# A change to a kernel

A Trainium2 kernel in Tile. Each change is traced through the code before it is run; then its result is given, and at the end why.

## The inputs

From the reference program:

~~~python
D_MODEL = 1024
BATCH = 1
SEQ = 256
DEPTH = 2
N_MIXERS = 2
HEAD_DIM = 64
FOX_HEADS = D_MODEL // HEAD_DIM
DIL_HEADS = D_MODEL // HEAD_DIM
DIL_CONFIGS = ((128, 1), (512, 4), (2048, 16))
N_DIL_GROUPS = len(DIL_CONFIGS)
ROPE_THETA = 500000.0
ROPE_DIM = HEAD_DIM // 4
D_FF = 2816
Q_BLOCK = 128
EPS = 1e-6
MACARON_WEIGHT = 0.5
N_SUBLAYERS = 3
N_FOX_LAYERS = (DEPTH + 1) // 2
N_DIL_LAYERS = DEPTH // 2
FOX_IN = 3 * FOX_HEADS * HEAD_DIM + FOX_HEADS
DIL_IN = N_DIL_GROUPS * 3 * DIL_HEADS * HEAD_DIM
kernel_name = "hybrid_fox_dilated_macaron_adaln"
_drawn_inputs = setup_inputs
def setup_inputs(seed: int = 0) -> dict:
    key = jax.random.key(seed)
    ks = jax.random.split(key, 20)
    D = D_MODEL
    nrm = jax.random.normal
    x = nrm(ks[0], (BATCH, SEQ, D), jnp.float32)
    c = nrm(ks[1], (BATCH, D), jnp.float32)
    offs = jax.random.randint(ks[2], (BATCH, 1), 0, 4096, dtype=jnp.int32)
    positions = (offs + jnp.arange(SEQ, dtype=jnp.int32)[None, :]).astype(jnp.int32)
    mod_w = nrm(ks[3], (DEPTH, D, N_SUBLAYERS * 3 * D), jnp.float32) * (0.5 * D ** -0.5)
    mod_b = nrm(ks[4], (DEPTH, N_SUBLAYERS * 3 * D), jnp.float32) * 0.01
    norm_g = 1.0 + 0.02 * nrm(ks[5], (DEPTH, N_SUBLAYERS, D), jnp.float32)
    ffn_w_gate = nrm(ks[6], (DEPTH, 2, D, D_FF), jnp.float32) * D ** -0.5
    ffn_w_up = nrm(ks[7], (DEPTH, 2, D, D_FF), jnp.float32) * D ** -0.5
    ffn_w_down = nrm(ks[8], (DEPTH, 2, D_FF, D), jnp.float32) * D_FF ** -0.5
    fox_w_in = nrm(ks[9], (N_FOX_LAYERS, D, FOX_IN), jnp.float32) * D ** -0.5
    fox_b_f = jax.random.uniform(ks[10], (N_FOX_LAYERS, FOX_HEADS), jnp.float32, 1.0, 6.0)
    fox_q_g = 1.0 + 0.02 * nrm(ks[11], (N_FOX_LAYERS, HEAD_DIM), jnp.float32)
    fox_k_g = 1.0 + 0.02 * nrm(ks[12], (N_FOX_LAYERS, HEAD_DIM), jnp.float32)
    fox_w_out = nrm(ks[13], (N_FOX_LAYERS, FOX_HEADS * HEAD_DIM, D), jnp.float32) * (FOX_HEADS * HEAD_DIM) ** -0.5
    dil_w_in = nrm(ks[14], (N_DIL_LAYERS, D, DIL_IN), jnp.float32) * D ** -0.5
    dil_q_g = 1.0 + 0.02 * nrm(ks[15], (N_DIL_LAYERS, N_DIL_GROUPS, HEAD_DIM), jnp.float32)
    dil_k_g = 1.0 + 0.02 * nrm(ks[16], (N_DIL_LAYERS, N_DIL_GROUPS, HEAD_DIM), jnp.float32)
    dil_w_out = nrm(ks[17], (N_DIL_LAYERS, DIL_HEADS * HEAD_DIM, D), jnp.float32) * (DIL_HEADS * HEAD_DIM) ** -0.5
    return {"x": x, "c": c, "positions": positions, "mod_w": mod_w, "mod_b": mod_b,
            "norm_g": norm_g, "ffn_w_gate": ffn_w_gate, "ffn_w_up": ffn_w_up,
            "ffn_w_down": ffn_w_down, "fox_w_in": fox_w_in, "fox_b_f": fox_b_f,
            "fox_q_g": fox_q_g, "fox_k_g": fox_k_g, "fox_w_out": fox_w_out,
            "dil_w_in": dil_w_in, "dil_q_g": dil_q_g, "dil_k_g": dil_k_g, "dil_w_out": dil_w_out}
def setup_inputs(seed=0):
    import zlib
    import numpy as np
    out = dict(_drawn_inputs(seed))
    spreads = {}
    factors = {'mod_b': 5.295,
     'norm_g': 8.0,
     'fox_q_g': 8.0,
     'fox_k_g': 8.0,
     'dil_q_g': 8.0,
     'dil_k_g': 8.0}
    for name, (base, spread) in spreads.items():
        noise = np.random.default_rng([zlib.crc32(name.encode()), seed]).standard_normal(out[name].shape)
        drawn = base * np.exp(spread * noise) if base else spread * noise
        out[name] = __import__('jax').numpy.asarray(drawn.astype(out[name].dtype))
    for name, factor in factors.items():
        out[name] = (out[name] * factor).astype(out[name].dtype)
    return out
~~~

## The kernel

This version passes the check below. Parts that the changes do not touch are left out, as marked.

~~~python
import heapq
from collections import deque
from contextlib import ExitStack
import concourse.bass as bass
import concourse.tile as tile
from concourse import mybir
from concourse._compat import with_exitstack
F32 = mybir.dt.float32
F32R = mybir.dt.float32r
I32 = mybir.dt.int32
BF16 = mybir.dt.bfloat16
AF = mybir.ActivationFunctionType
OP = mybir.AluOpType
AX = mybir.AxisListType
P = 128
D = 1024
S = 256
NT = S // P
KT = D // P
DFF = 2816
NF = DFF // P
H = 16
HD = 64
HG = 4
ROPE = 8
lo8, hi8 = slice(0, ROPE), slice(ROPE, 2 * ROPE)
OPEN_PE = 0
OPEN_GROUPS = (2, 2, 2, 1, 1)
OPEN_HEAD = 4
# ... lines 30 to 44 stand in the diff
LAG = 4
FIRST = 4
TURN1 = 3
PUMP_FFN = 50
PUMP_FOX = 32
PUMP_DIL = 70
MOD_DELAY = 4
ACT_DELAY = 3
NORM_FOX = 5
NORM_DIL = 9
RAWS = 4
AHEAD = 6
MAN = 0
RI_DELAY = 1
SLACK = 50000.0
AT_LEAST = 2
BEHIND = 2
SLIP = 1000.0
REL = 1
QUIET0 = 5
QUIET1 = 0
QUIETM = 8
HEAD_GAP = 2
MODS_A = ((0, 0, 2), (0, 1, 0), (0, 1, 1))
MODS_FOX = ((0, 1, 2), (0, 2, 0), (0, 2, 1))
MODS_B = ((0, 2, 2), (1, 0, 0), (1, 0, 1))
MODS_B2 = ((1, 0, 2), (1, 1, 0), (1, 1, 1))
MODS_DIL = ((1, 1, 2), (1, 2, 0), (1, 2, 1))
MODS_C = ((1, 2, 2),)
NG = H // HG
CUM = P
GW = HG * HD
DIL = ((128, 1), (512, 4), (2048, 16))
ND = len(DIL)
EPS = 1e-6
NEG = -1.0e30
BIG = 3.0e38
MAGIC = 12582912.0
# ... lines 83 to 88 left out
def trunk_kernel(ctx, tc, x_in, c_in, positions, mod_w, mod_b, norm_g, w_gate, w_up, w_down,
# ... lines 90 to 92 left out
    const = ctx.enter_context(tc.tile_pool(name="const", bufs=1))
    main = ctx.enter_context(tc.tile_pool(name="main", bufs=1))
# ... lines 95 to 97 left out
    ps = ctx.enter_context(tc.tile_pool(name="ps", bufs=1, space=bass.MemoryType.PSUM))
# ... lines 99 to 131 left out
    def block_bank():
        return ps.tile([P, 2, S], F32, tag="bank", bufs=8, name="block_bank")
    def bank4():
        return ps.tile([P, 4, P], F32, tag="bank", bufs=8, name="bank4")
# ... lines 136 to 158 left out
    ident = const.tile([P, P], F32, name="ident")
    nc.gpsimd.memset(ident, 0.0)
    nc.gpsimd.affine_select(out=ident, in_=ident, compare_op=OP.not_equal, fill=1.0, base=0,
                            pattern=[[-1, P]], channel_multiplier=1)
    ones = const.tile([P, P], F32R, name="ones")
    nc.gpsimd.memset(ones.bitcast(F32), 1.0)
    mhalf = const.tile([P, 8], F32, name="mhalf")
    nc.gpsimd.memset(mhalf, -0.5)
    x = []
    for t in range(NT):
        x.append(main.tile([P, D], F32, tag=f"x{t}", name=f"x{t}"))
    hTh = main.tile([P, NT, KT, P], F32R, name="hTh")
    hTl = main.tile([P, NT, KT, P], F32R, name="hTl")
    ccols = const.tile([P, 1, KT], F32, name="ccols")
    gbcol = const.tile([P, 3, KT], F32, name="gbcol")
    ccol, (g00, shift_b, scale_b) = ccols[:, 0, :], (gbcol[:, i, :] for i in range(3))
    quiet = [0, 0]
    class Weights:
        def __init__(self):
            self.plan, self.raws, self.parts, self.stamps = [], [], [], []
            self.loaded = self.hi = self.lo = self.used = self.live = 0
            self.started = False
        def load(self):
            if self.loaded < len(self.plan):
# ... lines 183 to 186 left out
                self.raws.append(raw)
# ... lines 188 to 192 left out
        def split_hi(self):
# ... lines 194 to 196 left out
            act.copy(wh, self.raws[self.hi])
            self.parts.append((wh, wl))
            self.stamps.append(now[0])
            self.hi += 1
            self.live += 1
        def split_lo(self):
            wh, wl = self.parts[self.lo]
            dve.tensor_sub(wl, self.raws[self.lo], wh.bitcast(F32))
# ... lines 205 to 227 left out
    class Mods:
        def __init__(self, order):
            self.steps = [(v, k) for v in order for k in range(KT)]
            self.loaded, self.done, self.open = 0, 0, 0
            self.raws, self.biases, self.dst = deque(), deque(), {}
# ... lines 233 to 244 left out
        def load(self):
            if self.loaded < len(self.steps):
# ... lines 247 to 250 left out
                self.raws.append(raw)
                self.loaded += 1
        def run(self):
            v, k = self.steps[self.done]
            l, s, j = v
            if k == 0:
                assert not self.open
                self.open += 1
                self.acc = main.tile([P, D], F32, tag="acc", bufs=1, name="acc")
            acc, raw = self.acc, self.raws.popleft()
            dve.scalar_tensor_tensor(acc, raw, ccol[:, k:k + 1], self.bias_tile if k == 0 else acc,
                                           op0=OP.mult, op1=OP.add)
# ... lines 263 to 273 left out
        def finish(self, v, acc):
            def hi():
# ... lines 276 to 280 left out
                act.copy(ah, acc)
                at(1, lambda: lo(ah, al))
            def lo(ah, al):
                dve.tensor_sub(al, acc, ah.bitcast(F32))
                for h in range(2):
                    sl = slice(h * 512, (h + 1) * 512)
                    at(MOD_DELAY, lambda sl=sl, h=h: spread(sl, ah[:, sl], al[:, sl], h))
            def spread(sl, ah, al, h):
                dst = mods[v]
                bp = bank()
                pe.matmul(bp, ones, ah, start=True, stop=False)
                pe.matmul(bp, ones, al, start=False, stop=True)
                if v[2] == 1:
                    dve.scalar_tensor_tensor(dst[:, sl], bp, 1.0, dst[:, sl], op0=OP.add, op1=OP.mult)
                elif v[2] == 2 and v[1] != 1:
                    act.activation(dst[:, sl], bp, AF.Copy, scale=0.5)
                else:
                    act.copy(dst[:, sl], bp)
# ... lines 299 to 320 left out
    def mm_blocks(o, k, wh, wl, first, last):
        for i in range(4):
            blk, out_i = slice(i * P, (i + 1) * P), o[i // 2][:, i % 2]
# ... lines 324 to 330 left out
    def square(t, h, ss):
        junk = main.tile([P, 512], BF16, tag="junk", bufs=2, name="junk")
        act.activation(junk, x[t][:, h * 512:(h + 1) * 512], AF.Square, scale=1.0 / 32.0,
                             accum_out=ss[:, h:h + 1])
    def rms_scale(ss):
        ms = main.tile([P, 1], F32, tag="msq", bufs=4, name="msq")
        dve.scalar_tensor_tensor(ms, ss[:, 0:1], EPS, ss[:, 1:2], op0=OP.add, op1=OP.add)
# ... lines 338 to 340 left out
    class Boundary:
# ... lines 342 to 347 left out
        def half(self, h):
            return slice(h * 512, (h + 1) * 512)
# ... lines 350 to 352 left out
        def add(self, h):
            t, sl = self.t, self.half(h)
            dve.tensor_add(x[t][:, sl], x[t][:, sl], self.g[h])
            if self.last:
                dst = out[0].rearrange("(j r) d -> r j d", r=NT)[t] if n_sub > 3 else out[0, t * P:(t + 1) * P, :]
                nc.sync.dma_start(dst[:, sl], x[t][:, sl])
            else:
                square(t, h, self.ss)
        def gain(self, h):
# ... lines 362 to 367 left out
        def scale(self, h):
            if not self.last:
                dve.scalar_tensor_tensor(self.u[h], self.u[h], self.rs, mods[self.next + (0,)][:, self.half(h)],
                                               op0=OP.mult, op1=OP.add)
        def turn(self, h, low=True):
            if self.last:
                return
            t, tp, ks = self.t, bank4(), slice(h * 4, (h + 1) * 4)
            for k in range(4):
                pe.transpose(tp[:, k, :], self.u[h][:, k * P:(k + 1) * P], ident)
            act.copy(hTh[:, t, ks, :], tp)
            self.low = lambda: dve.tensor_sub(hTl[:, t, ks, :], tp, hTh[:, t, ks, :].bitcast(F32))
            if low:
                self.low()
    def two_tiles(n, n_first, products, pump):
# ... lines 383 to 389 left out
        for i in range(n):
            ready.append(weights.need())
# ... lines 392 to 398 left out
    def plan_out(n_k, src):
        for k in range(n_k):
            weights.plan.append(([D], lambda raw, k=k: [(raw, src[k * P:(k + 1) * P, :])]))
    def out_phase(n_k, ah, al, l, s, pump, ready=None):
        ys = [[bank() for _ in range(2)] for _ in range(NT)]
        def products(k, w, t, halves=(0, 1)):
            while ready is not None and (k, t) not in ready:
                tick()
            for h in halves:
                sl = slice(h * 512, (h + 1) * 512)
# ... lines 409 to 413 left out
        def last_units(t, h):
            for i in range(LAG):
                if len(ws) <= i:
                    ws.append(weights.need())
# ... lines 418 to 424 left out
        b0.add(0)
        b0.gain(0)
# ... lines 427 to 429 left out
        b0.add(1)
        b0.gain(1)
        b0.root()
        b0.scale(0)
        b0.scale(1)
# ... lines 435 to 437 left out
        at(3, lambda: b1.add(0))
# ... lines 439 to 443 left out
        b1.add(1)
        b1.gain(0)
        b1.root()
        b0.last or b0.low()
        b1.gain(1)
        b1.scale(0)
        b1.scale(1)
        at(TURN1, lambda: b1.turn(0))
        at(TURN1 + 1, lambda: b1.turn(1))
    def plan_ffn(l, i, opened):
# ... lines 454 to 456 left out
        def tail():
            for u in range(KT // 2):
                weights.plan.append(([2, 512], lambda raw, u=u: [(raw[:, :, 0:256], rows(wg, u, 2560, 256)),
# ... lines 460 to 462 left out
        for c, (c0, src) in enumerate((c0, src) for c0 in range(0, 2560, 512) for src in (wg, wu)):
            if c >= opened:
                for u in range(KT // 2):
                    weights.plan.append(([2, 512], lambda raw, u=u, c0=c0, src=src: [(raw, rows(src, u, c0, 512))]))
# ... lines 467 to 469 left out
    def ffn(l, i, s, pool, n_first, new_mods, permute=False, opening=None):
# ... lines 471 to 496 left out
        def evacuate(dh, dl, src):
            act.copy(dh, src)
# ... lines 499 to 503 left out
        def combine_lead(t, sg, up):
            dve.tensor_mul(sg[:, 0:256], sg[:, 0:256], up)
            def turn():
                tp = bank4()
                for b in range(2):
                    pe.transpose(tp[:, b, :], sg[:, b * P:(b + 1) * P], ident)
                ks = slice(NF - 2, NF)
                if permute:
                    half = P // NT
                    src = tp[:, 0:2, :].rearrange("p b (j r) -> p r b j", r=NT)
                    dh, dl = (a[:, :, ks, t * half:(t + 1) * half] for a in (aTh, aTl))
                else:
                    src = tp[:, 0:2, :]
                    dh, dl = (a[:, t, ks, :] for a in (aTh, aTl))
# ... lines 518 to 538 left out
    def open_trunk(wg, wu, pool):
# ... lines 540 to 550 left out
        def columns(rows, n, cols):
            cps = bank()
            pe.transpose(cps[:, 0:n * KT], rows, ident[0:n * KT, 0:n * KT])
            dve.tensor_copy(cols.rearrange("p a k -> p (a k)"), cps[:, 0:n * KT])
# ... lines 555 to 558 left out
        for n in OPEN_GROUPS:
            groups.append((k0, n))
            k0 += n
        raws, ws = {}, {}
        uses = {}
        def normalize(t):
# ... lines 565 to 568 left out
            def half(h):
                xn = main.tile([P, 512], F32, tag="u", bufs=3, name="u")
                dve.tensor_scalar(xn, x[t][:, h * 512:(h + 1) * 512], rs, None, op0=OP.mult)
                tp = bank4()
                for k in range(4):
                    pe.transpose(tp[:, k, :], xn[:, k * P:(k + 1) * P], ident)
                act.copy(xT[:, t, h * 4:(h + 1) * 4, :], tp)
            return [lambda: half(0), lambda: half(1)]
        def load_mod(q, rows):
            k0, n = groups[q]
            for k in range(rows.start, rows.stop, 2):
                raw = pool.tile([P, 2, 2, 2 * P], F32, tag="oraw", bufs=8, name="oraw")
                for i in range(2):
                    one = raw[:, i, :, 0:n * P]
                    nc.sync.dma_start(one, dram(mod_w, (k + i) * P * 9 * D + k0 * P, [[9 * D, P], [D, 2], [1, n * P]]))
                    raws[q, k + i] = one
        def load_weights(q):
            k0, n = groups[q]
            for k in range(k0, k0 + n):
                rows = slice(k * P, (k + 1) * P)
                raw = rawp.tile([P, 2, 512], F32, tag="raw", bufs=RAWS, name="raw")
                nc.sync.dma_start(raw[:, 0], wg[rows, 0:512])
                nc.sync.dma_start(raw[:, 1], wu[rows, 0:512])
                ws[0, k] = raw
                if k % 2 == 0:
                    raw = rawp.tile([P, 2, 512], F32, tag="raw", bufs=RAWS, name="raw")
                    nc.sync.dma_start(raw, wg[k * P:(k + 2) * P, 512:1024].rearrange("(k p) n -> p k n", p=P))
                    ws[1, k] = raw
        def split(key):
            raw = ws[key]
            wh = wp.tile([P, 2, 512], F32R, tag="wh", name="wh")
            wl = wp.tile([P, 2, 512], F32R, tag="wl", name="wl")
            act.copy(wh, raw)
            dve.tensor_sub(wl, raw, wh.bitcast(F32))
            ws[key] = wh, wl
            uses[key] = 2
            weights.live += 1
        accs = {}
# ... lines 607 to 617 stand in the diff
        def modulate(q, between, meanwhile):
# ... lines 619 to 625 stand in the diff
                        pe.matmul(cp[:, n * j + i:n * j + i + 1], a[:, j, i * P:(i + 1) * P], c,
                                         start=m == 0, stop=m == len(terms) - 1)
            between()
            ks = slice(k0, k0 + n)
            sb = pool.tile([P, 2, 2], F32, tag="sb", bufs=4, name="sb")
            dve.scalar_tensor_tensor(sb[:, 1, 0:n], cp[:, n:2 * n], 1.0, scale_b[:, ks], op0=OP.add, op1=OP.add)
            dve.tensor_mul(sb[:, 1, 0:n], sb[:, 1, 0:n], g00[:, ks])
            dve.tensor_add(sb[:, 0, 0:n], cp[:, 0:n], shift_b[:, ks])
            hk = pool.tile([P, NT, 2, P], F32, tag="hk", bufs=2, name="hk")
            for i in range(n):
                dve.tensor_scalar(hk[:, :, i, :], xT[:, :, k0 + i], sb[:, 1, i:i + 1], sb[:, 0, i:i + 1],
                                        op0=OP.mult, op1=OP.add)
            for t in range(NT):
                opened[0] = act.copy(hTh[:, t, ks, :], hk[:, t, 0:n])
            meanwhile()
            for t in range(NT):
                opened[1] = dve.tensor_sub(hTl[:, t, ks, :], hk[:, t, 0:n], hTh[:, t, ks, :].bitcast(F32))
        def pieces(q):
            k0, n = groups[q]
            ks = range(k0, k0 + n)
            return [(0, k, i, i) for k in ks for i in range(2)] + [(1, k - k % 2, k % 2, 2) for k in ks]
        def products(piece):
            w, wk, i, o = piece
            wh, wl = ws[w, wk]
            k = wk + (i if w else 0)
            mm_blocks(outs[o], k, wh[:, i], wl[:, i], k == 0, k == KT - 1)
            uses[w, wk] -= 1
            if not uses[w, wk]:
                weights.release()
            tick()
        def keys(q):
            k0, n = groups[q]
            return [kw for k in range(k0, k0 + n) for kw in ([(0, k), (1, k)] if k % 2 == 0 else [(0, k)])]
        nq = len(groups)
        head, rest = range(0, OPEN_HEAD), range(OPEN_HEAD, KT - OPEN_PE)
        load_mod(0, range(KT))
        load_weights(0)
        halves = normalize(0) + normalize(1)
# ... lines 664 to 666 left out
        for q in range(nq):
            todo = keys(q)
# ... lines 669 to 681 left out
                split(todo.pop(0))
            if q + 1 < nq:
                reduce(q + 1, range(OPEN_MEAN, OPEN_HEAD))
            else:
                weights.start()
            for piece in backlog:
                products(piece)
            todo = pieces(q)
            cut = len(todo) if q == nq - 1 else max(0, len(todo) - OPEN_HOLD)
            for piece in todo[:cut]:
                products(piece)
            backlog = todo[cut:]
        return outs
    def causal(ap, nblk, base):
        nc.gpsimd.affine_select(out=ap, in_=ap, compare_op=OP.is_ge, fill=NEG, base=base,
                                pattern=[[-1, nblk * P]], channel_multiplier=1)
    def head_norm(o, pool, then):
        sq = pool.tile([P, 8, HD], F32, tag="sq", bufs=1, name="sq")
        act.activation(sq.rearrange("p a b -> p (a b)"), o, AF.Square, scale=0.125)
        ms = pool.tile([P, 8], F32, tag="hms", bufs=3, name="hms")
        dve.tensor_reduce(ms, sq, axis=AX.X, op=OP.add)
        nc.gpsimd.tensor_scalar(ms, ms, EPS, None, op0=OP.add)
        rs = pool.tile([P, 8], F32, tag="hrs", bufs=3, name="hrs")
        nc.gpsimd.tensor_tensor(rs, ms, mhalf, op=OP.pow)
        def scale():
            qn = pool.tile([P, 8, HD], F32, tag="qn", bufs=2, name="qn")
            dve.tensor_tensor(qn, o.rearrange("p (a b) -> p a b", b=HD),
                                    rs[:, :, None].to_broadcast([P, 8, HD]), op=OP.mult)
            then(qn)
        at(HEAD_GAP, scale)
    turned, keep = set(), []
    def head_transpose(qn, qT, kT, t, gain):
        turned.add((id(qT), t))
        keep.append(qT)
        tp = bank4()
        for b in range(4):
            pe.transpose(tp[:, b, :], qn[:, 2 * b:2 * b + 2, :].rearrange("p a b -> p (a b)"), ident)
# ... lines 719 to 724 stand in the diff
        sums = pool.tile([P, NT, HG], F32, tag="sums", bufs=2, name="sums")
        pts = {}
        def scores(i, t):
            n, m = mask(t)
            lg = bank()
            logits(i, t, lg)
            lo = pool.tile([P, 512], F32, tag="lo", bufs=LO_BUFS, name="lo")
            nm = pool.tile([P, 1], F32, tag="nm", bufs=4, name="nm")
            dve.tensor_tensor_reduce(out=lo[:, 0:n], in0=lg[:, 0:n], in1=m, scale=-1.0, scalar=BIG,
                                           op0=OP.add, op1=OP.min, accum_out=nm)
            act.activation(lo[:, 0:n], lo[:, 0:n], AF.Exp, bias=nm, scale=-1.0,
                                 accum_out=sums[:, t, i:i + 1])
            pts[i, t] = lo
        def turn(i, t):
            n, _ = mask(t)
            nb = n // P
            lo = pts[i, t]
            tp = bank4()
            for b in range(nb):
                pe.transpose(tp[:, b, :], lo[:, b * P:(b + 1) * P], ident)
            pt = pool.tile([P, 4, P], F32, tag="pt", bufs=4, name="pt")
            act.copy(pt[:, 0:nb, :], tp[:, 0:nb, :])
            pts[i, t] = pt
        def values(i, t):
            if ob[0] is None:
                ob[0] = ps.tile([P, HG // 2, NT, P], F32, tag="bank", bufs=8, name="obank")
            o = ob[0][(i % 2) * HD:(i % 2 + 1) * HD, i // 2, t, :]
            vb = vblk(i, t)
            for b, v in enumerate(vb):
                pe.matmul(o, v, pts[i, t][:, b, :], start=b == 0, stop=b == len(vb) - 1)
        def close():
            ri = pool.tile([P, NT, HG], F32, tag="ri", bufs=2, name="ri")
            dve.reciprocal(ri, sums)
            wide = pool.tile([P, NT, HG, HD], F32, tag="on", bufs=2, name="wide")
            act.copy(wide, ri[:, :, :, None].to_broadcast([P, NT, HG, HD]))
            at(RI_DELAY, lambda: normalize(wide))
        def normalize(wide):
            rb = ps.tile([P, HG // 2, NT, P], F32, tag="bank", bufs=8, name="rbank")
# ... lines 763 to 769 stand in the diff
            ks = slice(2 * g, 2 * g + 2)
            for t in range(NT):
                act.copy(oTh[t][:, ks, :], on[:, :, t, :])
                dve.tensor_sub(oTl[t][:, ks, :], on[:, :, t, :], oTh[t][:, ks, :].bitcast(F32))
                done.update(((2 * g, t), (2 * g + 1, t)))
        for s, (i, t) in enumerate(steps):
            base = first + s * gap
            at(base, lambda i=i, t=t: scores(i, t))
            at(base + delays[0], lambda i=i, t=t: turn(i, t))
            at(max(pv_first + s * gap, base + sum(delays)), lambda i=i, t=t: values(i, t))
        at(max(pv_first, first + sum(delays)) + (len(steps) - 1) * gap, close)
    def plan_in(w, cols, kk):
        def loads(raw, u):
            r, c = [], 0
            for c0, n in cols:
                r.append((raw[:, :, c:c + n], w[u * kk * P:(u + 1) * kk * P, c0:c0 + n].rearrange("(k p) n -> p k n", p=P)))
                c += n
            return r
        for u in range(KT // kk):
            weights.plan.append(([kk, sum(n for _, n in cols)], lambda raw, u=u: loads(raw, u)))
    def in_proj(width, kk, pump, n_first=0):
        o = [bank() for _ in range(NT)]
        def products(u, wt, t):
            for i in range(kk):
                k = u * kk + i
                mm3(o[t][:, 0:width], hTh[:, t, k, :], hTl[:, t, k, :], wt[0][:, i, :], wt[1][:, i, :],
                    k == 0, k == KT - 1)
        two_tiles(KT // kk, n_first, products, pump)
# ... lines 798 to 813 stand in the diff
        for r in (0, 2 * H):
            dve.tensor_copy(idr[r:r + H, :], ident[r:r + H, r:r + H])
        gcol = const.tile([P, 2], F32, name="fgcol")
        for i, gsrc in enumerate((fox_q_g, fox_k_g)):
            for r in range(2):
                nc.sync.dma_start(gcol[r * HD:(r + 1) * HD, i:i + 1], gsrc.rearrange("o d -> d o"))
        bf = const.tile([P, NT, H], F32, name="bf")
        for t in range(NT):
            nc.sync.dma_start(bf[:, t, :], dram(fox_b_f, 0, [[0, P], [1, H]]))
        yield
        gain = const.tile([P, 1], F32, name="fgain")
        dve.scalar_tensor_tensor(gain, gcol[:, 0:1], HD ** -0.5, gcol[:, 1:2], op0=OP.mult, op1=OP.mult)
        tabs["fox"] = masks, tri, neg1, idr, gain, bf
    def plan_fox():
        w = fox_w_in[0]
        for kind, g in FOX_ORDER:
            if kind == "v":
                plan_in(w, [(2 * D + g * GW, GW)] + ([(3 * D, H)] if g == 0 else []), 2 if g == 0 else 4)
            else:
                plan_in(w, [(g * GW, GW), (D + g * GW, GW)], 2)
        plan_out(KT, fox_w_out[0])
    def fox(l, pool, n_first):
        pump = Pump(MODS_FOX, PUMP_FOX)
        masks, tri, neg1, idr, gain, bf = tabs["fox"]
        done = set()
        oTh = [pool.tile([P, KT, P], F32R, tag=f"oTh{t}", name=f"oTh{t}") for t in range(NT)]
        oTl = [pool.tile([P, KT, P], F32R, tag=f"oTl{t}", name=f"oTl{t}") for t in range(NT)]
        fl = pool.tile([P, NT, CUM], F32, name="fl")
        nc.gpsimd.memset(fl, 0.0)
        ncum = pool.tile([CUM, S], F32R, name="ncum")
        def forget(v):
            z = pool.tile([P, NT, H], F32, name="fz")
            for t in range(NT):
                dve.tensor_add(z[:, t, :], v[t][:, GW:GW + H], bf[:, t, :])
            e = pool.tile([P, NT, H], F32, name="fe")
            dve.scalar_tensor_tensor(e, z, -1.0, z, op0=OP.mult, op1=OP.max)
            act.activation(e, e, AF.Exp, scale=-1.0)
            u = pool.tile([P, NT, H], F32, name="fu")
            ln = pool.tile([P, NT, H], F32, name="fln")
            d = pool.tile([P, NT, H], F32, name="fd")
            ru = pool.tile([P, NT, H], F32, name="fru")
            def log():
                dve.tensor_scalar(u, e, 1.0, None, op0=OP.add)
                act.activation(ln, u, AF.Ln)
                dve.scalar_tensor_tensor(d, u, -1.0, e, op0=OP.add, op1=OP.subtract)
                dve.reciprocal(ru, u)
                dve.tensor_mul(d, d, ru)
            def close():
                dve.tensor_sub(ln, d, ln)
                for r in (0, 2 * H):
                    dve.scalar_tensor_tensor(fl[:, :, r:r + H], z, 0.0, ln, op0=OP.min, op1=OP.add)
# ... lines 865 to 870 stand in the diff
                for b in range(t + 1):
                    pe.matmul(cp, fl[:, b, :], tri if b == t else neg1, start=b == 0, stop=b == t)
                act.copy(ncum[:, cols], cp)
                low = slice(2 * H, 3 * H)
# ... lines 875 to 881 stand in the diff
                pe.matmul(lg[:, 0:n], qT[lo_p:lo_p + HD, pair, t * P:(t + 1) * P],
                          kT[lo_p:lo_p + HD, pair, 0:n], start=False, stop=True)
            return (logits, lambda t: ((t + 1) * P, masks[t]),
                    lambda i, t: [vt[g][b][:, i * HD:(i + 1) * HD] for b in range(t + 1)])
        vt = {}
        qkT = {}
        def do_v(g):
            lead = n_first if FOX_ORDER[0] == ("v", g) else 0
            vp = in_proj(GW + (H if g == 0 else 0), 2 if g == 0 else 4, pump, lead)
            v = [pool.tile([P, GW], F32, tag=f"v{t}", bufs=3, name=f"v{t}") for t in range(NT)]
            for t in range(NT):
                act.copy(v[t], vp[t][:, 0:GW])
            if g == 0:
                forget(vp)
                at(CUM_DELAY, cumulate)
            vt[g] = v
        def do_qk(g):
            qk = in_proj(2 * GW, 2, pump, n_first if FOX_ORDER[0] == ("qk", g) else 0)
            qT = pool.tile([P, 2, S], F32, tag="qT", bufs=2, name="qT")
            kT = pool.tile([P, 2, S], F32, tag="kT", bufs=2, name="kT")
            for t in range(NT):
                head_norm(qk[t], pool, lambda qn, t=t: at(
                    NORM_FOX + t - HEAD_GAP, lambda: head_transpose(qn, qT, kT, t, gain)))
            qkT[g] = qT, kT
        def do_heads(g):
            attention(g, FOX_FIRST[g], 1, (T_FOX, PV_FOX), FOX_PV[g], *heads(g, *qkT[g]), oTh, oTl, done, pool)
        for kind, g in FOX_ORDER:
            if kind == "v":
                do_v(g)
            else:
                do_qk(g)
                do_heads(g)
        out_phase(KT, lambda t, k: oTh[t][:, k, :], lambda t, k: oTl[t][:, k, :], l, 1, pump, done)
    def rope_tables(pool, cpool):
        n8 = ROPE
        def tiny(name, dt=F32):
            return pool.tile([P, NT, n8], dt, name=name)
# ... lines 919 to 928 left out
        dve.tensor_tensor(ang, pf[:, :, None].to_broadcast([P, NT, n8]),
                                inv[:, None, :].to_broadcast([P, NT, n8]), op=OP.mult)
# ... lines 931 to 935 left out
        def wrap(v):
            dve.tensor_scalar(rnd, v, MAGIC, None, op0=OP.add)
            dve.tensor_scalar(rnd, rnd, MAGIC, None, op0=OP.subtract)
# ... lines 939 to 943 left out
        for cst in reversed(INV_2PI):
            for part in (al, ah.bitcast(F32)):
                o = turns if first else term
                dve.tensor_scalar(o, part, cst, None, op0=OP.mult)
                yield from wrap(o)
                if not first:
                    dve.tensor_add(turns, turns, term)
                    yield from wrap(turns)
                first = False
        res = []
        for name, shift in (("cos", 0.25), ("sin", 0.0)):
            a = tiny(name)
            dve.tensor_scalar(a, turns, shift, None, op0=OP.add)
            yield from wrap(a)
            dve.tensor_scalar(a, a, TWO_PI, PI_IN, op0=OP.mult, op1=OP.min)
            dve.tensor_scalar(a, a, -PI_IN, None, op0=OP.max)
            act.activation(a, a, AF.Sin)
            res.append(a)
            yield
        return res
    def dil_tables():
        pool = const
        gb = main.tile([P, 2, ND, HD], F32, tag="gy", bufs=2, name="gb")
        gcol = pool.tile([P, 2, ND], F32, name="gcol")
        for i, gsrc in enumerate((dil_q_g, dil_k_g)):
            nc.sync.dma_start(gb[:, i], dram(gsrc, 0, [[0, P], [HD, ND], [1, HD]]))
            for r in range(2):
                nc.sync.dma_start(gcol[r * HD:(r + 1) * HD, i, :], gsrc[0].rearrange("g d -> d g"))
        cos, sin = yield from rope_tables(pool, const)
        gain = pool.tile([P, ND], F32, name="gain")
        dve.scalar_tensor_tensor(gain, gcol[:, 0], HD ** -0.5, gcol[:, 1], op0=OP.mult, op1=OP.mult)
        for r in range(2):
            dve.memset(gain[r * HD:r * HD + 2 * ROPE, :], HD ** -0.5)
        ctab = pool.tile([P, NT, ND, 2, 2 * ROPE], F32, name="ctab")
        stab = pool.tile([P, NT, ND, 2, 2 * ROPE], F32, name="stab")
        for t in range(NT):
            for i in range(2):
                cb = cos[:, t, None, :].to_broadcast([P, ND, ROPE])
                sb = sin[:, t, None, :].to_broadcast([P, ND, ROPE])
                dve.tensor_tensor(ctab[:, t, :, i, lo8], gb[:, i, :, lo8], cb, op=OP.mult)
                dve.tensor_tensor(ctab[:, t, :, i, hi8], gb[:, i, :, hi8], cb, op=OP.mult)
                dve.scalar_tensor_tensor(stab[:, t, :, i, lo8], gb[:, i, :, hi8], -1.0, sb,
# ... lines 986 to 992 stand in the diff
            nc.gpsimd.iota(its[b], pattern=[[-1, P]], base=P, channel_multiplier=1)
        yield
        for b in range(2, 4):
            d = DIL[b - 1][1]
            assert d % NT == 0
            dve.tensor_scalar(its[b], its[b], d // NT - 1, None, op0=OP.bitwise_and)
            for t in range(NT):
                dve.tensor_scalar(masks[t][:, b, :], its[b], 0.0, NEG, op0=OP.not_equal, op1=OP.mult)
            yield
        for t in range(NT):
            m = masks[t]
            for b in range(4):
                window = DIL[max(b - 1, 0)][0]
                off = t - b if b < 2 else 0
                if b < 2:
                    nc.gpsimd.memset(m[:, b, :], 0.0)
                nc.gpsimd.affine_select(out=m[:, b, :], in_=m[:, b, :], compare_op=OP.is_ge, fill=NEG, base=off,
                                        pattern=[[-NT, P]], channel_multiplier=NT)
                if window < S:
                    nc.gpsimd.affine_select(out=m[:, b, :], in_=m[:, b, :], compare_op=OP.is_ge, fill=NEG,
                                            base=window - off, pattern=[[NT, P]], channel_multiplier=-NT)
        tabs["dil"] = masks, ctab, stab, gain
    def plan_dil():
        w = dil_w_in[0]
        def col(g, i, hg):
            return (g * 3 + i) * D + hg * GW
        for hg in range(NG):
            for g in range(ND):
                plan_in(w, [(col(g, 0, hg), GW), (col(g, 1, hg), GW)], 2)
            plan_in(w, [(col(0, 2, hg), GW), (col(1, 2, hg), GW)], 2)
            plan_in(w, [(col(2, 2, hg), GW)], 4)
        plan_out(KT, dil_w_out[0])
    def dilated(l, pool, n_first):
        pump = Pump(MODS_DIL, PUMP_DIL)
        masks, ctab, stab, gain = tabs["dil"]
        done = set()
        oTh = [pool.tile([P, KT, P], F32R, tag=f"oTh{t}", name=f"oTh{t}") for t in range(NT)]
# ... lines 1030 to 1037 stand in the diff
            dve.tensor_tensor(a, q4[:, :, :, both], tab(ctab, both, 2 * ROPE), op=OP.mult)
            dve.tensor_tensor(b[:, :, :, lo8], q4[:, :, :, hi8], tab(stab, lo8, ROPE), op=OP.mult)
            dve.tensor_tensor(b[:, :, :, hi8], q4[:, :, :, lo8], tab(stab, hi8, ROPE), op=OP.mult)
            dve.tensor_tensor(q4[:, :, :, both], a, b, op=OP.add)
        def heads(qTs, kTs, vs):
            def logits(i, t, lg):
# ... lines 1044 to 1052 stand in the diff
            def vblk(i, t):
                hs = slice(i * HD, (i + 1) * HD)
                return [vs[0][0][:, hs], vs[1][0][:, hs], vs[t][1][:, hs], vs[t][2][:, hs]]
            return logits, lambda t: (4 * P, masks[t].rearrange("p b n -> p (b n)")), vblk
        for hg in range(NG):
            last = hg == NG - 1
# ... lines 1059 to 1071 stand in the diff
            vs = [[] for _ in range(NT)]
            attention(hg, DIL_FIRST, 1 if last else 2, (T_DIL, PV_DIL), DIL_PV, *heads(qTs, kTs, vs), oTh, oTl, done, pool)
            vp = in_proj(2 * GW, 2, pump)
            for t in range(NT):
                v = pool.tile([P, 2, GW], F32, tag=f"v{t}", bufs=1, name=f"v{t}")
                act.copy(v.rearrange("p g n -> p (g n)"), vp[t])
                vs[t] += [v[:, 0, :], v[:, 1, :]]
            vp = in_proj(GW, 4, pump)
            for t in range(NT):
                v = pool.tile([P, GW], F32, tag=f"w{t}", bufs=1, name=f"w{t}")
                act.copy(v, vp[t][:, 0:GW])
                vs[t].append(v)
        out_phase(KT, lambda t, k: oTh[t][:, k, :], lambda t, k: oTl[t][:, k, :], l, 1, pump, done)
    def permute_tokens():
        half = P // NT
        spill = dp.tile([S, D], F32, name="spill")
        for t in range(NT):
            nc.sync.dma_start(spill[t * P:(t + 1) * P, :], x[t])
        def reload():
            for r in range(NT):
                x[r] = main.tile([P, D], F32, tag=f"x{r}", name=f"xp{r}")
                nc.sync.dma_start(x[r], spill.rearrange("(j r) d -> r j d", r=NT)[r])
        at(4, reload)
    tabs = {}
    plan_ffn(0, 0, 3)
    plan_fox()
    plan_ffn(0, 1, 0)
    plan_ffn(1, 0, 0)
    plan_dil()
    plan_ffn(1, 1, 0)
    with tc.tile_pool(name="open", bufs=1) as op, in_order():
        opening = open_trunk(w_gate[0, 0], w_up[0, 0], op)
    with tc.tile_pool(name="ffnA", bufs=1) as fp, in_order(MAN & 1):
        vectors.start()
        spread_out(12, fox_tables())
        ffn(0, 0, 0, fp, 0, MODS_A, opening=opening)
    if n_sub == 1:
        return
    with tc.tile_pool(name="fox", bufs=1) as ap, in_order(MAN & 4):
# ... lines 1111 to 1113 left out
    with tc.tile_pool(name="ffnB", bufs=1) as fp, in_order(MAN & 2):
# ... lines 1115 to 1122 left out
    with tc.tile_pool(name="dil", bufs=1) as ap, in_order(MAN & 8):
# ... lines 1124 to 1126 left out
    with tc.tile_pool(name="ffnC", bufs=1) as fp, in_order(MAN & 2):
# ... lines 1128 to 1131 left out
_OUTS = [((1, S, D), 'float32')]
def build(inputs, **kw):
# ... lines 1134 to 1137 left out
    for name in _INS:
        a = _np.ascontiguousarray(inputs[name])
        arrays[f"in_{name}_dram"] = a
        args.append(nc.dram_tensor(f"in_{name}_dram", a.shape, mybir.dt.from_np(a.dtype), kind="ExternalInput").ap())
    for i, (shape, dtype) in enumerate(_OUTS):
        dt = mybir.dt.from_np(_np.dtype(dtype))
        args.append(nc.dram_tensor(f"out_{i}_dram", shape, dt, kind="ExternalOutput").ap())
# ... lines 1145 to 1152 left out
~~~

## The check

Each version is built for the chip and then run in the instruction-level simulator with its race detector on. The run must end, and the outputs must be finite and agree with the reference within bounds. A version can fail by a data race, a semaphore race, a deadlock, NaN or inf, wrong values, a read of memory that it has not written, or a refusal by the build. The simulator fills memory that was never written with NaN and refuses most reads of bytes that still belong to an earlier tile. Tile gives a tile its slot at its first write; tiles of one tag take their slots in the order in which the code first writes them, while other ready work may be reordered; a deadlock over slots is found when the kernel is built.

## Change 1, to the kernel above

~~~diff
--- before.py
+++ after.py
@@ -30,15 +30,16 @@
 OPEN_SPLIT = 2
 OPEN_MEAN = 2
 OPEN_HOLD = 2
+OPEN_ACCS = 2
 LO_BUFS = 2
 T_FOX = 3
 T_DIL = 3
 PV_FOX = 2
 PV_DIL = 2
-FOX_FIRST = (7, 7, 7, 7)
+FOX_FIRST = (18, 7, 7, 9)
 FOX_PV = (0, 0, 14, 0)
 CUM_DELAY = 9
-FOX_ORDER = (("v", 0), ("qk", 0), ("qk", 1), ("v", 1), ("qk", 2), ("qk", 3), ("v", 2), ("v", 3))
+FOX_ORDER = (("qk", 0), ("v", 0), ("v", 1), ("qk", 1), ("qk", 2), ("qk", 3), ("v", 2), ("v", 3))
 DIL_FIRST = 12
 DIL_PV = 20
 WBUFS = 7
@@ -607,11 +608,11 @@
         def reduce(q, rows, extra=()):
             n = groups[q][1]
             for k in rows:
-                if k < 2:
+                if k < OPEN_ACCS:
                     accs[q, k] = pool.tile([P, 2, 2 * P], F32, tag=f"cacc{k}", bufs=2, name=f"cacc{k}")[:, :, 0:n * P]
                     dve.tensor_scalar(accs[q, k], raws[q, k], ccol[:, k:k + 1], None, op0=OP.mult)
                 else:
-                    dve.scalar_tensor_tensor(accs[q, k % 2], raws[q, k], ccol[:, k:k + 1], accs[q, k % 2],
+                    dve.scalar_tensor_tensor(accs[q, k % OPEN_ACCS], raws[q, k], ccol[:, k:k + 1], accs[q, k % OPEN_ACCS],
                                                    op0=OP.mult, op1=OP.add)
                 if extra:
                     extra.pop(0)()
@@ -619,7 +620,7 @@
             k0, n = groups[q]
             cp = bank()
             terms = [(raws[q, k], ccol[:, k:k + 1]) for k in range(KT - OPEN_PE, KT)]
-            terms += [(accs[q, i], ones.bitcast(F32)[:, 0:1]) for i in range(2)]
+            terms += [(accs[q, i], ones.bitcast(F32)[:, 0:1]) for i in range(OPEN_ACCS)]
             for j in range(2):
                 for i in range(n):
                     for m, (a, c) in enumerate(terms):
@@ -719,6 +720,22 @@
         tok = slice(t * P, (t + 1) * P)
         dve.tensor_scalar(qT[:, :, tok], tp[:, 0:2, :], gain, None, op0=OP.mult)
         act.copy(kT[:, :, tok], tp[:, 2:4, :])
+    def head_stack(qn, qs, ks, kl, t, gain):
+        turned.add((id(qs), t))
+        keep.append(qs)
+        tp = bank4()
+        for b in range(4):
+            pe.transpose(tp[:, b, :], qn[:, 2 * b:2 * b + 2, :].rearrange("p a b -> p (a b)"), ident)
+        tok = slice(t * P, (t + 1) * P)
+        for e in range(2):
+            own, other = (slice(r * HD, (r + 1) * HD) for r in (e, 1 - e))
+            q, k = tp[own, 0:2, :], tp[own, 2:4, :]
+            qh, kh = qs[own, e, :, tok], ks[own, e, :, tok]
+            act.activation(qh, q, AF.Copy, scale=gain[own])
+            act.copy(kh, k)
+            dve.scalar_tensor_tensor(qs[other, e, :, tok], q, gain[own], qh.bitcast(F32), op0=OP.mult, op1=OP.subtract)
+            dve.tensor_sub(kl[own, :, tok], k, kh.bitcast(F32))
+            act.copy(ks[other, e, :, tok], k)
     def attention(g, first, gap, delays, pv_first, logits, mask, vblk, oTh, oTl, done, pool):
         steps = [(i, t) for i in range(HG) for t in range(NT)]
         ob = [None] * NT
@@ -763,7 +780,7 @@
             for pair in range(HG // 2):
                 for t in range(NT):
                     cols = wide[:, t, 2 * pair:2 * pair + 2, :].rearrange("p a b -> p (a b)")
-                    pe.matmul(rb[:, pair, t, :], cols, ident, start=True, stop=True)
+                    pe.transpose(rb[:, pair, t, :], cols, ident)
             on = pool.tile([P, HG // 2, NT, P], F32, tag="on", bufs=2, name="on")
             act.copy(on, rb)
             dve.tensor_mul(on, ob[0], on)
@@ -798,16 +815,16 @@
         return o
     def fox_tables():
         masks = []
+        tables = [const.tile([P, 4, P], F32, tag=f"table{t}", name=f"table{t}") for t in range(NT)]
         for t in range(NT):
-            m = const.tile([P, (t + 1) * P], F32, name=f"fmask{t}")
+            m = tables[t][:, 0:t + 1].rearrange("p b n -> p (b n)")
             nc.gpsimd.memset(m, 0.0)
             causal(m, t + 1, t * P)
             masks.append(m)
-        tri = const.tile([P, P], F32, name="tri")
+        tri, neg1 = tables[1][:, 2], tables[1][:, 3]
         nc.gpsimd.memset(tri, -1.0)
         nc.gpsimd.affine_select(out=tri, in_=tri, compare_op=OP.is_ge, fill=0.0, base=0,
                                 pattern=[[1, P]], channel_multiplier=-1)
-        neg1 = const.tile([P, P], F32, name="neg1")
         nc.gpsimd.memset(neg1, -1.0)
         idr = const.tile([CUM, H], F32R, name="idr")
         nc.gpsimd.memset(idr.bitcast(F32), 0.0)
@@ -865,6 +882,7 @@
             at(2, log)
             at(4, close)
         def cumulate():
+            turned.add("cum")
             for t in range(NT):
                 cols = slice(t * P, (t + 1) * P)
                 cp = bank()[0:CUM, 0:P]
@@ -875,7 +893,7 @@
                 dve.tensor_sub(ncum[low, cols], cp[low, :], ncum[low, cols].bitcast(F32))
         def heads(g, qT, kT):
             def logits(i, t, lg):
-                assert all((id(qT), q) in turned for q in range(t + 1))
+                assert "cum" in turned and all((id(qT), q) in turned for q in range(t + 1))
                 h = g * HG + i
                 lo_p, pair, n = (i % 2) * HD, i // 2, (t + 1) * P
                 pe.matmul(lg[:, 0:S], idr[:, h:h + 1].to_broadcast([CUM, P]), ncum, start=True, stop=False)
@@ -986,7 +1004,7 @@
                                                op0=OP.mult, op1=OP.mult)
                 dve.tensor_tensor(stab[:, t, :, i, hi8], gb[:, i, :, lo8], sb, op=OP.mult)
                 yield
-        masks = [pool.tile([P, 4, P], F32, name=f"dmask{t}") for t in range(NT)]
+        masks = [pool.tile([P, 4, P], F32, tag=f"table{t}", name=f"table{t}") for t in range(NT)]
         its = {}
         for b in range(2, 4):
             its[b] = main.tile([P, P], I32, tag="junk", bufs=2, name="mi")
@@ -1030,8 +1048,8 @@
         oTl = [pool.tile([P, KT, P], F32R, tag=f"oTl{t}", name=f"oTl{t}") for t in range(NT)]
         def rope(qn, t, g):
             q4 = qn.rearrange("p (i h) d -> p i h d", i=2)
-            a = pool.tile([P, 2, HG, 2 * ROPE], F32, tag="ra", bufs=2, name="ra")
-            b = pool.tile([P, 2, HG, 2 * ROPE], F32, tag="rb", bufs=2, name="rb")
+            a = pool.tile([P, 2, HG, 2 * ROPE], F32, tag="ra", bufs=1, name="ra")
+            b = pool.tile([P, 2, HG, 2 * ROPE], F32, tag="rb", bufs=1, name="rb")
             def tab(tb, sl, n):
                 return tb[:, t, g, :, None, sl].to_broadcast([P, 2, HG, n])
             both = slice(0, 2 * ROPE)
@@ -1044,9 +1062,14 @@
                 assert all((id(q), r) in turned for q in qTs for r in range(NT))
                 lo_p, pair = (i % 2) * HD, i // 2
                 c = 0
-                for g in range(ND):
-                    keys = slice(0, S) if g == 0 else slice(t * P, (t + 1) * P)
-                    n = keys.stop - keys.start
+                qs, ks, kl = qTs[0], *kTs[0]
+                e, tok, own = i % 2, slice(t * P, (t + 1) * P), slice(lo_p, lo_p + HD)
+                pe.matmul(lg[:, 0:S], qs[:, e, pair, tok], ks[:, e, pair, :], start=True, stop=False)
+                pe.matmul(lg[:, 0:S], qs[own, e, pair, tok], kl[own, pair, :], start=False, stop=True)
+                c = S
+                for g in range(1, ND):
+                    keys = slice(t * P, (t + 1) * P)
+                    n = P
                     pe.matmul(lg[:, c:c + n], qTs[g][lo_p:lo_p + HD, pair, t * P:(t + 1) * P],
                                      kTs[g][lo_p:lo_p + HD, pair, keys], start=True, stop=True)
                     c += n
@@ -1059,13 +1082,19 @@
             qTs, kTs = [], []
             for g in range(ND):
                 qk = in_proj(2 * GW, 2, pump, n_first if hg == 0 and g == 0 else 0)
-                qT = pool.tile([P, 2, S], F32, tag=f"qT{g}", bufs=1, name=f"qT{g}")
-                kT = pool.tile([P, 2, S], F32, tag=f"kT{g}", bufs=1, name=f"kT{g}")
+                if g == 0:
+                    qT = pool.tile([P, 2, 2, S], F32R, tag="qs", name="qs")
+                    kT = (pool.tile([P, 2, 2, S], F32R, tag="ks", name="ks"),
+                          pool.tile([P, 2, S], F32R, tag="kl", name="kl"))
+                else:
+                    qT = pool.tile([P, 2, S], F32, tag=f"qT{g}", bufs=1, name=f"qT{g}")
+                    kT = pool.tile([P, 2, S], F32, tag=f"kT{g}", bufs=1, name=f"kT{g}")
                 for t in range(NT):
                     def then(qn, t=t, g=g, qT=qT, kT=kT):
                         rope(qn, t, g)
                         at(NORM_DIL + t - HEAD_GAP,
-                           lambda: head_transpose(qn, qT, kT, t, gain[:, g:g + 1]))
+                           lambda: head_transpose(qn, qT, kT, t, gain[:, g:g + 1]) if g else
+                           head_stack(qn, qT, *kT, t, gain[:, 0:1]))
                     head_norm(qk[t], pool, then)
                 qTs.append(qT)
                 kTs.append(kT)
~~~

### Trace

1. Hunks, in order.
 - Constants: `OPEN_ACCS = 2`, `FOX_FIRST = (18, 7, 7, 9)`, and `FOX_ORDER` with `("qk", 0)` before `("v", 0)`.
 - `reduce` and `modulate`: literal 2 becomes `OPEN_ACCS`; tags `cacc0`, `cacc1`.
 - New `head_stack`: one "bank" tile, writes `qs`, `ks`, `kl`.
 - `normalize` in attention: `pe.matmul(..., ident)` becomes `pe.transpose` into `rb`.
 - `fox_tables`: masks, `tri` and `neg1` become slices of `table0`, `table1` in `const`.
 - `cumulate` and fox `logits`: a build-time marker `"cum"`.
 - `dil_tables`: masks take tags `table0`, `table1`.
 - `rope`: `ra`, `rb` go from two buffers to one.
 - Dilated `logits` and tiles: group 0 uses split F32R operands `qs`, `ks`, `kl`.

2. `OPEN_ACCS` equals the old literal. `k < 2`, `k % 2` and `range(2)` are unchanged in value, so the hunk generates the same instructions.

3. Fox order, with time 0 at the `do_heads(0)` call. `products` runs once per unit and tile, taken as one tick (the loop of `two_tiles` is left out). v0 has kk=2, so 4 units x 2 tiles = 8 ticks. `forget(vp)` is then traced, and `at(CUM_DELAY, cumulate)` lands at 8+9 = 17. The first scores are at 18. Can `"cum" in turned` fail? 17 < 18, so not under this count; `log` at 10 and `close` at 12 fill `fl` before 17. Transposes of qk0 are at 5 and 6.

4. Values of heads 0 start at 18+3+2 = 23 and look up `vt[0]`, set at 8. v1 takes 2 x 2 = 4 ticks, to 12; qk1 ends at 20; heads 1 scores run 27 to 34, after heads 0 scores (18 to 25). Heads 0 close at 30, and heads 1 values start at 32. `vt[1]` is set at 12.

5. qk2 ends at 28: its transposes at 33 and 34 reuse the `qT` slot of qk0, last read at 25. Heads 2 scores are 35 to 42, values 42 to 49; v2 ends at 40, in time. qk3 ends at 36, transposes at 41 and 42, reusing qk1's slot, last read at 34. Heads 3 scores start at 45, values at 50; v3 is copied at 44 into v0's slot, last read at 30. No slot is requested before its last reader is traced.

6. Pt ring, 4 slots: heads 2 turns are 38 to 45, values 42 to 49. Heads 3 turn 0 is at 48 and takes the slot of heads 2 step 4, read at 46. This holds.

7. Loads: `plan_fox` iterates `FOX_ORDER` too, so the weight plan follows the new order with the same widths, `[(2 * D + g * GW, GW)] + [(3 * D, H)]` for v0. `n_first` moves to qk0 through `FOX_ORDER[0] == ("qk", g)`; qk0 and v0 both have kk=2.

8. `head_stack` shapes: `q = tp[own, 0:2, :]` is [64,2,128]; `qs[own, e, :, tok]` is [64,2,128]. For e=0, own is partitions 0:64; for e=1, 64:128. Writes: ACT writes `qs[own]`, DVE writes `qs[other]`, so both e planes have all 128 partitions for both tokens blocks. `ks` is written on own and other by ACT. `kl[own]` over both e covers 128 partitions. Nothing that `logits` reads is unwritten.

9. Legality: `tp` is PSUM fp32, read by ACT and DVE. Each DVE instruction has one PSUM tensor input and one SBUF one, within the PSUM page's limit of one PSUM tensor. Input starts at 0 and output at 64 in `qs[other]`: is a shift legal? The Trainium skill's VectorE page, in its model of held instructions, tracks input and output start quadrants separately and treats a change of either as a wait, not an error. SBUF inputs `gain[own]` and `qh` share a quadrant, so the two-SBUF-input hazard does not arise. For ACT writing `ks[other]`, the shift is a whole 64 partitions; no printed rule forbids it, though the skill does not state it for ScalarE. This stays a small residual.

10. Algebra: head i sits at partition (i%2)*64 and pair i//2, matching `e = i % 2` and `own`. The K=128 product gives qh·kh on own plus ql·kh on other, since `ks[other]` is k rounded to F32R again, which equals kh. The second product adds qh·kl. Only ql·kl is missing, a second-order term. `gain` multiplies q once in both `qh` and the DVE form, as `head_transpose` did.

11. PSUM groups in `lg`: group 0 is start=True/stop=False, then start=False/stop=True on columns 0:256. Groups 1 and 2 then start=True on 256:384 and 384:512 of the same bank. A start clears the whole bank's bits on the quadrants its output touches, per the skill's PSUM page, so here a group 1 matmul between the two group 0 matmuls would lose the first sum. The code writes both group 0 matmuls first, and PE executes its queue in program order. Could the scheduler swap them? All depend on the same bank; group 0's operands are produced first, and `modulate` issues the same shape, column groups with starts in one bank, in sequence. After stop, cleared bits leave the data, so later starts are harmless. A swap is not shown by any printed line.

12. Lifetime of `qs`, `ks`, `kl`, one slot each. Attention for hg is called at time 0; scores run 12 to 12+14 = 26. The two v projections take 8+4 = 12 ticks, and group 0 of hg+1 ends at 20. `head_stack` follows at 20+9 = 29, later than 26. With the last hg the gap is 1, shorter. The previous `qT0` also had one slot, and these are first written at that same tick.

13. The assertion `(id(q), r) in turned` uses `id(qs)`, added by `head_stack`, with `keep` holding the tile. `kTs[0]` is a tuple, unpacked by `*kTs[0]` and by `*kT`; `kT` and `g` are bound as defaults of `then`.

14. `pe.transpose(rb, cols, ident)` computes cols.T @ ident with fp32 in and out: the same result. Its four slices are disjoint and none accumulates.

15. Tables: `tables[t][:, 0:t + 1]` flattens to (t+1)*128 contiguous columns, as `causal` expects. `tri` is block 2 and `neg1` block 3 of `table1`; masks[1] uses blocks 0 and 1, so they do not overlap. Reusing `table{t}` in `dil_tables` makes its first write wait for fox's last read. If that generator ran before fox ended, it could block; the call is left out. Every block of the dilated masks is written: b=2,3 by DVE, b=0,1 by the memset.

16. `ra`, `rb` with one buffer: four consecutive DVE operations write then read them, so the next rope waits only for the last add.

17. Space: group 0 tiles go from 4096 to 4096+4096+2048 = 10240 bytes, +6144. Rope saves 2 x 512 = 1024. Const loses 512+1024+512+512 = 2560. Net at the dil phase is +2560 bytes; the total cannot be formed.

18. Weighing: nothing certain was found. The riskiest new access is group 0's two-matmul accumulation beside later starts in one bank, closed by the order in step 11. Residuals are the ScalarE write shifted by 64 partitions, the space total, the unseen placement of `dil_tables`, and the one-tick margin of `cumulate`. The forecast is a pass.

Verdict before the run: it passes the check (chance of passing: 77 in 100).

### Result

The version passed the check.

## Why change 1 passed

A near version read memory that it had not written, or went out of bounds:

~~~text
RuntimeError: Attempt to read data for sbuf tensor ncum_2429 (id: 365) accessed memory that's potentially conflicting with
  - aTh_783 (line 473, id: 130)
~~~

From that version to this one:

~~~diff
--- before.py
+++ after.py
@@ -39,5 +39,5 @@
 FOX_FIRST = (18, 7, 7, 9)
 FOX_PV = (0, 0, 14, 0)
-CUM_DELAY = 12
+CUM_DELAY = 9
 FOX_ORDER = (("qk", 0), ("v", 0), ("v", 1), ("qk", 1), ("qk", 2), ("qk", 3), ("v", 2), ("v", 3))
 DIL_FIRST = 12
@@ -883,4 +883,5 @@
             at(4, close)
         def cumulate():
+            turned.add("cum")
             for t in range(NT):
                 cols = slice(t * P, (t + 1) * P)
@@ -893,5 +894,5 @@
         def heads(g, qT, kT):
             def logits(i, t, lg):
-                assert all((id(qT), q) in turned for q in range(t + 1))
+                assert "cum" in turned and all((id(qT), q) in turned for q in range(t + 1))
                 h = g * HG + i
                 lo_p, pair, n = (i % 2) * HD, i // 2, (t + 1) * P
~~~

The tightest point is `ncum`. `FOX_ORDER` now puts `("qk", 0)` first, so heads 0 are queued before v0 is projected, and only v0 leads to `forget` and `cumulate`, the writer of `ncum`.

Count ticks from `do_heads(0)`, one per unit and tile (that loop of `two_tiles` is left out). v0 takes 4 × 2 = 8. `at(CUM_DELAY, cumulate)` then falls at 8 + 9 = 17, one tick before the first `logits`, which `FOX_FIRST = (18, 7, 7, 9)` places at 18. The code thus writes `ncum` before `pe.matmul(lg[:, 0:S], ..., ncum, ...)` reads it.

The near version's `CUM_DELAY = 12` puts the writer at 20, after the scores of ticks 18 and 19. A read issued in code before its write has no write to wait for. The message names the tensor: a read of `ncum_2429` met bytes potentially conflicting with the earlier tile `aTh_783`.

The marker `turned.add("cum")` and its assert add no instruction. They would stop a build traced in the wrong order; the value 9 is what keeps the order.

In the kernel before the change v0 came first: `cumulate` was due 9 ticks after it, heads 0 at 8 + 7 = 15.

The trace in hindsight. The forecast was right. Step 3 decided it: 17 < 18, with the tick per unit and tile assumed because that loop is left out. The pass, beside the near failure at 12, agrees with that count.

Step 5 is false where it says "No slot is requested before its last reader is traced": `lo` has `LO_BUFS = 2` and `T_FOX = 3`, so the third score asks for a slot at first + 2, while the first turn reads it at first + 3.

Step 18 ranked the group 0 accumulation riskiest and left `cumulate`'s margin as a residual; the near run shows that margin was the tight one.

The result settles the space total and the unseen placement of `dil_tables`. The ScalarE write shifted by 64 partitions is not settled for the chip.

To carry over. When a reordering queues a consumer before the projection that feeds its operand, count the ticks to the operand's delayed writer and to the first read, and check that the write is issued first in the code.
